# A change to a kernel

A Trainium2 kernel in Tile. Each change is traced through the code before it is run; then its result is given, and at the end why.

## The inputs

From the reference program:

~~~python
D_MODEL = 1024
BATCH = 1
SEQ = 1024
DEPTH = 1
GRID_W = 64
N_HEADS_A = 8
HEAD_DIM = 64
W_ATTN = N_HEADS_A * HEAD_DIM
WIN_H = 8
WIN_W = 16
N_BLOCKS_B = 8
BLOCK_W = 64
W_LRU = N_BLOCKS_B * BLOCK_W
CONV_W = 4
C_LRU = 8.0
SPLITS = (W_ATTN, W_ATTN, W_ATTN, W_ATTN, W_LRU, W_LRU, D_MODEL, D_MODEL)
D_IN = sum(SPLITS)
ALPHA = (2 * DEPTH) ** 0.25
BETA = (8 * DEPTH) ** -0.25
LN_EPS = 1e-5
kernel_name = "hybrid_natten_rglru_deepnorm_encoder"
_drawn_inputs = setup_inputs
def setup_inputs(seed: int = 0) -> dict:
    key = jax.random.key(seed)
    ks = jax.random.split(key, 16)
    f32 = jnp.float32
    D = D_MODEL
    x = jax.random.normal(ks[0], (BATCH, SEQ, D), f32)
    emb_ln_g = 1.0 + 0.01 * jax.random.normal(ks[1], (D,), f32)
    emb_ln_b = 0.01 * jax.random.normal(ks[2], (D,), f32)
    w_in = jax.random.normal(ks[3], (DEPTH, D, D_IN), f32) * D ** -0.5
    rpb = 0.1 * jax.random.normal(ks[4], (DEPTH, N_HEADS_A, 2 * WIN_H - 1, 2 * WIN_W - 1), f32)
    conv_w = jax.random.normal(ks[5], (DEPTH, CONV_W, W_LRU), f32) * CONV_W ** -0.5
    conv_b = 0.01 * jax.random.normal(ks[6], (DEPTH, W_LRU), f32)
    lru_gate_w = jax.random.normal(ks[7], (DEPTH, 2, 2, N_BLOCKS_B, BLOCK_W, BLOCK_W), f32) * BLOCK_W ** -0.5
    lru_gate_b = 0.01 * jax.random.normal(ks[8], (DEPTH, 2, 2, N_BLOCKS_B, BLOCK_W), f32)
    a_c = jax.random.uniform(ks[9], (DEPTH, 2, W_LRU), f32, 0.9, 0.999)
    a_base = a_c ** (1.0 / C_LRU)
    lru_lambda = jnp.log(a_base) - jnp.log1p(-a_base)
    w_branch_attn = jax.random.normal(ks[10], (DEPTH, W_ATTN, D), f32) * (W_ATTN ** -0.5) * BETA
    w_branch_lru = jax.random.normal(ks[11], (DEPTH, W_LRU, D), f32) * (W_LRU ** -0.5) * BETA
    b_merge = 0.01 * jax.random.normal(ks[12], (DEPTH, 2, D), f32)
    w_out = jax.random.normal(ks[13], (DEPTH, D, D), f32) * (D ** -0.5) * BETA
    ln_g = 1.0 + 0.01 * jax.random.normal(ks[14], (DEPTH, D), f32)
    ln_b = 0.01 * jax.random.normal(ks[15], (DEPTH, D), f32)
    return {"x": x, "emb_ln_g": emb_ln_g, "emb_ln_b": emb_ln_b, "w_in": w_in, "rpb": rpb,
            "conv_w": conv_w, "conv_b": conv_b, "lru_gate_w": lru_gate_w, "lru_gate_b": lru_gate_b,
            "lru_lambda": lru_lambda, "w_branch_attn": w_branch_attn, "w_branch_lru": w_branch_lru,
            "b_merge": b_merge, "w_out": w_out, "ln_g": ln_g, "ln_b": ln_b}
def setup_inputs(seed=0):
    import zlib
    import numpy as np
    out = dict(_drawn_inputs(seed))
    spreads = {}
    factors = {'emb_ln_g': 5.257,
     'emb_ln_b': 4.091,
     'rpb': 8.0,
     'conv_b': 5.943,
     'lru_gate_b': 64.0,
     'w_branch_attn': 3.997,
     'b_merge': 35.963,
     'ln_g': 33.115,
     'ln_b': 32.956}
    for name, (base, spread) in spreads.items():
        noise = np.random.default_rng([zlib.crc32(name.encode()), seed]).standard_normal(out[name].shape)
        drawn = base * np.exp(spread * noise) if base else spread * noise
        out[name] = __import__('jax').numpy.asarray(drawn.astype(out[name].dtype))
    for name, factor in factors.items():
        out[name] = (out[name] * factor).astype(out[name].dtype)
    return out
~~~

## The kernel

This version passes the check below. Parts that the changes do not touch are left out, as marked.

~~~python
import itertools
import math
from contextlib import ExitStack
import concourse.bass as bass
import concourse.tile as tile
from concourse import mybir
from concourse._compat import with_exitstack
from concourse.masks import make_identity
F32 = mybir.dt.float32
F32R = mybir.dt.float32r
AF = mybir.ActivationFunctionType
ALU = mybir.AluOpType
P = 128
S = 1024
D = 1024
NK = D // P
H = 8
DH = 64
GR, GC = 16, 64
NT = S // P
HALF = 512
ALPHA = 2.0 ** 0.25
EPS = 1e-5
TWICE = 4.0
C_LRU = 8.0
N_PAIR = 17
WARM = 18, 4, 6
CONV_AT = (14, 31, 52, 73)
# ... lines 29 to 35 stand in the diff
BLOCKS = (1, 0, 6, 4, 3, 2, 5, 7)
SCORES = (0, 1, 2, 5, 6, 7, 3, 4)
PV_LAG = 3
FILL = (16, 20, 20, 20, 20, 20, 20, 20, 12)
BIAS_W = 7 * P
SM_CW, SM_CB, SM_GB, SM_LAM, SM_BM, SM_LN, SM_N = 0, 16, 20, 36, 44, 60, 76
HALVES = ((slice(0, 64), slice(64, P)), (slice(64, P), slice(0, 64)))
TILES = [(slice(0, GR), slice(8 * i, 8 * i + 8)) for i in range(NT)]
def near(t):
    return range(max(t - 1, 0), min(t + 2, NT))
def tiled(ap, n):
    return ap[:, n * HALF:(n + 1) * HALF].rearrange("p (j r c) -> p j r c", r=GR, c=8)
def gridded(ap, n):
    return ap.rearrange("p (r j c) -> p j r c", r=GR, c=8)[:, 4 * n:4 * n + 4]
@with_exitstack
def encoder_kernel(ctx, tc, x, xt, gb1, gb, w_qk, w_v, w_s, w_ba, w_bb, w_gate, smalls, bias, w_out, out):
    nc = tc.nc
    V, A, G, PE, SP = nc.vector, nc.scalar, nc.gpsimd, nc.tensor, nc.sync
    def pool(name, side="left", **kw):
        return tc.alloc_tile_pool(name=name, bufs=1, side=side, reuse_waits="tile", **kw)
    ps0 = tc.alloc_tile_pool(name="ps0", bufs=4, space=bass.MemoryType.PSUM, reuse_waits="tile")
    psg = tc.alloc_tile_pool(name="psg", bufs=1, space=bass.MemoryType.PSUM, reuse_waits="tile")
    banks = [ps0]
    dram = tc.alloc_tile_pool(name="dram", bufs=1, space=bass.MemoryType.DRAM)
    cst = pool("cst")
    hb = pool("hb")
    wsp = pool("wsp")
    hts = [pool(f"ht{c}") for c in (4, 3, 1, 2)]
    hb12 = pool("hb12", "right")
    turns = []
    places = itertools.chain((0, 1, 2, 3, 0, 1, 3, 0, 3, 2, 1, 3, 2, 0, 1), itertools.cycle((2, 3, 0, 1)))
    def bank(name):
        if turns:
            return banks[0].tile([P, HALF], F32, tag=next(turns[0]), bufs=2, name=name)
        if banks[0] is ps0:
            return ps0.tile([P, HALF], F32, tag=f"b{next(places)}", bufs=1, name=name)
        return banks[0].tile([P, HALF], F32, tag="bank", name=name)
    h_d = dram.tile([NT, P, D], F32, name="h_d")
    v_d = dram.tile([4, P, NT, 4 * DH], F32, name="v_d")
    q_d = dram.tile([H // 2, P, 2, S], F32, name="q_d")
    k_d = dram.tile([H // 2, P, 2, S], F32, name="k_d")
    rs_d = dram.tile([H, NT, P], F32, name="rs_d")
    za_d = dram.tile([4, P, S], F32, name="za_d")
    zb_d = dram.tile([4, P, S], F32, name="zb_d")
# ... lines 80 to 95 stand in the diff
                for c in "hl"]
    B11 = pair(hb, [P, 4, HALF], "b11")
    B21 = pair(hb, [P, 4, HALF], "b21")
    B22 = pair(hb, [P, 4, HALF], "b22")
    B12 = pair(hb12, [P, 4, HALF], "b12")
    blocks = [[B11, B12], [B21, B22]]
    def lo_of(eng, lo, full, hi):
        eng.tensor_tensor(lo, full, hi.bitcast(F32), ALU.subtract)
    def mm3(o, ops, quantum=None, first=True, last=True):
        prods = [p for (lh, ll), (rh, rl) in ops for p in ((lh, rh), (ll, rh), (lh, rl))]
        for i, (a, b) in enumerate(prods):
            PE.matmul(o, a, b, start=first and i == 0, stop=last and i == len(prods) - 1,
                      skip_group_check=not (first and last))
            if quantum and i % quantum == quantum - 1:
                yield
    def run(gen):
        for _ in gen:
            pass
    OPS = ("a11", "a12", "s2", "s1", "s3", "s4", "a22")
    INTO = dict(s2="a11", s3="a11", a22="a11", s4="s1")
    wpl = pool("wpl", "right")
    ln = pool("ln", "right")
    order = tc.manual_schedule(engines={V.engine, A.engine, G.engine, SP.engine})
    order.__enter__()
    v_tags = [f"w{o}{c}" for o in OPS for c in "hl"] + ["a11", "a22"]
    wv = [[wsp.tile([P, HALF], F32R, tag=t, bufs=2 if t == "a22" else 1, name=f"wv{c}{k}")
           for k, t in enumerate(v_tags[8 * c:8 * c + 8])] for c in range(2)]
    gb_t = [[wsp.tile([P, HALF], F32, tag=f"s{2 * z + c + 1}", name=f"gb{z}{c}") for c in range(2)] for z in range(2)]
# ... lines 124 to 133 left out
    def qk_hi(m):
        qk_w[m] = pair(wpl, [P, NK, P], f"wqk{m}", tag="w", bufs=2)
        A.copy(qk_w[m][0][:], qk_s[m][:])
    def qk_lo(m):
        hi, lo = qk_w[m]
        lo_of(G, lo[:], qk_s.pop(m)[:], hi[:])
# ... lines 140 to 150 left out
    def load_wv(c):
        for part in ((0,), (1,)) if c == 0 else ((0, 1),):
            k = 2 * (c % 2) + part[0]
            SP.dma_start(wvs[c // 2][:, k:k + len(part), :], w_v[c][:, part[0]:part[-1] + 1])
    def wv_hi(k):
        A.copy(wv[0][k][:], wvs[k // 4][:, k % 4, :])
    def wv_lo(k):
        lo_of(G, wv[1][k][:], wvs[k // 4][:, k % 4, :], wv[0][k][:])
    def warm_up(n):
        for _ in range(n):
            PE.matmul(clock[:, :P], zero[:], zero[:], start=True, stop=True)
    gps = [[psg.tile([P, HALF], F32, name=f"gps{z}{c}") for c in range(2)] for z in range(2)]
    halves = [slice(c * HALF, (c + 1) * HALF) for c in range(2)]
    def gb_spread(z, c):
        for k in range(4):
            r = 8 * z + 4 * c + k
            PE.transpose(gps[z][c][:, k * P:(k + 1) * P], gb_col[:, r:r + 1].to_broadcast([P, P]), ident[:])
    def gb_copy(z, c):
        A.copy(gb_t[z][c][:], gps[z][c][:])
    def ln_stats(i):
        st, mv, e = (ln.tile([P, n], F32, tag=f"ln{n}{c}", bufs=2, name=f"ln{i}{c}")
                     for n, c in ((12, "t"), (2, "m"), (4, "e")))
        sts[i] = st, mv, e[:, 3:4], e[:, 0:3]
        sd, ve = sts[i][2:]
        for c in range(2):
            V.bn_stats(st[:, 6 * c:6 * c + 6], xs[i][:, halves[c]])
        V.bn_aggr(mv[:], st[:].rearrange("p (c s) -> p c s", c=2))
# ... lines 178 to 184 stand in the diff
    def ln_rstd(i):
        st, mv, sd, ve = sts[i]
        V.reciprocal(sd, sd)
        V.tensor_scalar(ve[:, 1:2], sd, sd, ve[:, 0:1], ALU.mult, ALU.mult)
        V.tensor_scalar(sd, ve[:, 1:2], 1.5, sd, ALU.add, ALU.mult)
    def ln_v(i, c):
        z, (st, mv, sd, ve), sl = xs[i], sts[i], halves[c]
        V.scalar_tensor_tensor(z[:, sl], z[:, sl], mv[:, 0:1], gps[0][c][:], ALU.subtract, ALU.mult)
        if c == 0:
            ln_rstd(i)
        V.scalar_tensor_tensor(z[:, sl], z[:, sl], sd, gps[1][c][:], ALU.mult, ALU.add)
    def ln_scale(i):
        z, (st, mv, sd, ve) = xs[i], sts[i]
        ln_rstd(i)
        V.tensor_scalar(ve[:, 2:3], mv[:, 0:1], -1.0, sd, ALU.mult, ALU.mult)
        A.activation(z[:], z[:], AF.Identity, bias=ve[:, 2:3], scale=sd)
    def ln_g(i):
        z = xs[i]
        for c in range(2):
            for w, op in enumerate((ALU.mult, ALU.add)):
                G.tensor_tensor(z[:, halves[c]], z[:, halves[c]], gb_t[w][c][:], op)
    def keep(i):
        SP.dma_start(h_d[i], xs[i][:])
    xts, bcs, bcp, both_xt = {}, {}, {}, [None]
    def load_xt(i):
        pl, tag = {4: (hts[3], "ht2h"), 5: (hts[0], "ht4h"), 7: (hts[0], "ht4l")}.get(i, (None, None))
        if pl:
# ... lines 212 to 217 left out
    def sts_rest(i):
        ln_rstd(i)
        st, mv, sd, ve = sts[i]
        V.tensor_scalar(kept[:, 2 * i - 8:2 * i - 7], mv[:, 0:1], -1.0, sd, ALU.mult, ALU.mult)
        V.tensor_copy(kept[:, 2 * i - 7:2 * i - 6], sd)
# ... lines 223 to 226 left out
    def spread_copy(i):
        bcs[i] = wsp.tile([P, 1, P], F32, tag=f"s{i - 3}", name=f"bc{i}")
        A.copy(bcs[i][:, 0], bcp[i][:, P:2 * P])
    def centred(i):
        for kk in range(2):
            t = xts[i][:, 4 * kk:4 * kk + 4, :]
            V.tensor_tensor(t, t, bcp[i][:, :P].unsqueeze(1).to_broadcast([P, 4, P]), ALU.subtract)
            G.tensor_tensor(t, t, bcs[i][:].to_broadcast([P, 4, P]), ALU.mult)
    def affine(i, *kks):
        for kk in kks or BOTH:
            tps[i, kk] = pst.tile([P, HALF], F32, tag="bank", name=f"tp{i}_{kk}")
            for k4 in range(4):
                k = 4 * kk + k4
                g, b = (sm[:, SM_LN + 8 * z + k:SM_LN + 8 * z + k + 1] for z in range(2))
                A.activation(tps[i, kk][:, k4 * P:(k4 + 1) * P], xts[i][:, k, :], AF.Identity, bias=b, scale=g)
            turn_hi(i, kk)
            if kk == 0:
                tag = ("a22", "a21", "a12", "a22")[i - 4]
                tt[i, 3] = wsp.tile([P, 4, P], F32, tag=tag, bufs=2 if tag == "a22" else 1, name=f"t3_{i}")[:]
                A.copy(tt[i, 3], tp4(i, 0))
# ... lines 247 to 252 left out
        for k4 in range(4):
            k = 4 * kk + k4
            PE.transpose(tp[:, k4 * P:(k4 + 1) * P], xs[i][:, k * P:(k + 1) * P], ident[:])
    def ti(i):
        return slice((i % 4) * P, (i % 4 + 1) * P)
    def tp4(i, kk):
        return tps[i, kk][:].rearrange("p (k t) -> p k t", k=4)
    def turn_hi(i, kk):
        A.copy(blocks[kk][i // 4][0][:, :, ti(i)], tp4(i, kk))
    def turn_lo(i, kk):
        hi, lo = blocks[kk][i // 4]
        lo_of(V, lo[:, :, ti(i)], tp4(i, kk), hi[:, :, ti(i)])
    Ts = {}
    tt = {}
    def f(t, i):
        return t[:, :, ti(i)].bitcast(F32)
    def t_full(i):
        t12 = ln.tile([P, 2, 4, P], F32, tag="x", bufs=5, name=f"t12_{i}")
        tt[i, 1], tt[i, 2] = t12[:, 0], t12[:, 1]
        t1, t2, t3 = (tt[i, c] for c in (1, 2, 3))
        u0, u1 = tp4(i, 0), tp4(i, 1)
        V.tensor_tensor(t1, u0, f(B11[0], i), ALU.subtract)
        V.tensor_tensor(t1, t1, f(B11[1], i), ALU.subtract)
        V.tensor_tensor(t2, u1, t1, ALU.subtract)
        V.tensor_tensor(t3, u1, t3, ALU.subtract)
    def t_last(i):
        t4 = tt[i, 4] = tt[i, 2]
        V.tensor_tensor(t4, f(B21[0], i), t4, ALU.subtract)
# ... lines 281 to 287 stand in the diff
    vos, vn = {}, {}
    def v_part(i, kind, ks):
        if i not in vos:
            vos[i], vn[i] = bank(f"v{i}"), 0
        for k in ks:
            a = blocks[k // 4][i // 4][kind == "a"][:, k % 4, ti(i)]
            PE.matmul(vos[i][:], a, wv[kind == "w"][k][:], start=vn[i] == 0, stop=vn[i] == 23)
            vn[i] += 1
    outs = {}
    def v_hi(i):
        vs = outs["v", i] = ln.tile([P, H, 2, DH], F32R, tag="vs", bufs=2, name=f"vs{i}")
        A.copy(vs[:, :, 0, :], vos[i][:].rearrange("p (h d) -> p h d", d=DH))
    def v_lo(i):
        vs = outs["v", i]
        lo_of(V, vs[:, :, 1, :], vos.pop(i)[:].rearrange("p (h d) -> p h d", d=DH), vs[:, :, 0, :])
    def v_store(i):
        SP.dma_start(v_d[:, :, i, :].rearrange("h p c -> p h c"),
                     outs.pop(("v", i))[:].rearrange("p (h e) z d -> p h (e z d)", e=2).bitcast(F32))
    qos = {}
    def q_part(m, n, cols=slice(0, HALF)):
        if (m, n) not in qos:
            qos[m, n] = bank(f"q{m}_{n}")
        run(mm3(qos[m, n][:, cols], [([t[:, 4 * kk + k, :] for t in qk_w[m]], [t[:, k, cols] for t in blocks[kk][n]])
                                     for kk in range(2) for k in range(4)]))
    def q_hi(m, n):
        qs = outs["q", m, n] = ln.tile([P, 2, HALF], F32R, tag="vs", bufs=2, name=f"q{m}{n}")
        A.activation(qs[:, 0, :], qos[m, n][:], AF.Copy, scale=0.125)
    def q_lo(m, n):
# ... lines 316 to 339 left out
    def s_hi(p, o):
        if p < N_PAIR:
            s_w[p, o] = pair(wsp, [P, 4, P], f"w{o}_{p}", tag="w" + o)
            (G.tensor_copy if p and o in HI_POOL else A.copy)(s_w[p, o][0][:], s_a[p, o])
    def s_lo(p, o):
        if p < N_PAIR:
            hi, lo = s_w[p, o]
            lo_of(G if p and o in LO_POOL else V, lo[:], s_a[p, o], hi[:])
# ... lines 348 to 363 left out
    A.copy(gb_col[:], clock[:, 256:272])
# ... lines 365 to 373 left out
    for ks in (slice(0, 2), slice(2, 4)):
        A.copy(B11[0][:, ks, ti(0)], tp4(0, 0)[:, ks])
# ... lines 376 to 445 left out
    def t_places(*cs):
        for c in cs:
            Ts[c] = pair(hts[(4, 3, 1, 2).index(c)], [P, 4, HALF], f"ht{c}", tag=f"ht{c}")
# ... lines 449 to 477 left out
    spread_copy(4)
    centred(4)
    qk_prep(1)
    stats_t(5)
    v_part(2, "a", KS)
    v_part(3, "h", KS)
    v_part(3, "w", K0)
    spread(5)
    spread_copy(5)
    stats_t(6)
    centred(5)
    v_hi(2)
    v_part(3, "w", K1)
    v_part(3, "a", K0)
    spread(6)
    spread_copy(6)
    affine(4, 0)
    ln_sums(7)
    centred(6)
    v_lo(2)
    v_store(2)
    affine(4, 1)
    sts_rest(7)
    v_part(3, "a", K1)
    v_hi(3)
    lows_t(4)
    v_lo(3)
# ... lines 505 to 510 stand in the diff
    q_hi(0, 0)
    q_lo(0, 0)
# ... lines 513 to 521 stand in the diff
    t_lo(5, 2, 1, 3)
    affine(6)
    q_hi(1, 0)
    q_lo(1, 0)
    q_store(1, 0)
    affine(7)
    lows_t(6)
    t_full(6)
    s_load(0, "a11", "a12")
    for i in (4, 5):
        for kind in "hwa":
            v_part(i, kind, KS)
    v_hi(4)
    v_hi(5)
    t_hi(6, 2, 1, 3)
    t_lo(6, 2, 1, 3)
    s_load(0, "a21", "a22")
    v_lo(4)
    v_store(4)
    s_load(1, "a21")
    v_lo(5)
    v_store(5)
    lows_t(7)
    t_full(7)
    for kind in "hwa":
        v_part(6, kind, KS)
    v_hi(6)
    v_lo(6)
    v_store(6)
    t_hi(7, 2, 1, 3)
    t_lo(7, 2, 1, 3)
    s_load(1, "a12")
    s_sum(0, "s1", "s2", "s3", "s4")
    for kind in "hwa":
        v_part(7, kind, KS)
    v_hi(7)
    v_lo(7)
    s_load(1, "a11")
    v_store(7)
    for o in OPS[:3]:
        s_hi(0, o)
        s_lo(0, o)
    q_part(0, 1)
    for o in OPS[3:5]:
        s_hi(0, o)
        s_lo(0, o)
    q_hi(0, 1)
    q_lo(0, 1)
    q_store(0, 1)
    s_load(1, "a22")
    q_part(1, 1)
    for o in OPS[5:]:
        s_hi(0, o)
# ... lines 575 to 603 stand in the diff
        V.tensor_scalar(t0[:], lam, -1.0, None, ALU.mult)
        V.tensor_tensor(t0[:], lam, t0[:], ALU.min)
        A.activation(t0[:], t0[:], AF.Exp)
        yield
        V.tensor_scalar(t1[:], t0[:], 2.0, None, ALU.add)
        V.reciprocal(t1[:], t1[:])
        V.tensor_tensor(t0[:], t0[:], t1[:], ALU.mult)
        V.tensor_tensor(t1[:], t0[:], t0[:], ALU.mult)
        V.tensor_scalar(t2[:], t1[:], 1.0 / 21.0, 1.0 / 19.0, ALU.mult, ALU.add)
        yield
        for n in (17, 15, 13, 11, 9, 7, 5, 3, 1):
            V.tensor_tensor(t2[:], t2[:], t1[:], ALU.mult)
            V.tensor_scalar(t2[:], t2[:], 1.0 / n, None, ALU.add)
            if n in (13, 7, 1):
                yield
        V.tensor_tensor(t2[:], t2[:], t0[:], ALU.mult)
        V.tensor_scalar(t0[:], lam, -1.0, 0.0, ALU.mult, ALU.max)
        V.scalar_tensor_tensor(t0[:], t2[:], 2.0, t0[:], ALU.mult, ALU.add)
        V.tensor_scalar(sp[:], t0[:], C_LRU, None, ALU.mult)
        V.tensor_scalar(nsp[:], t0[:], -C_LRU, None, ALU.mult)
        yield
# ... lines 625 to 631 stand in the diff
        def consume(mi, n, add, o):
            dst = gridded(ups[m0 + mi][:, 2:2 + S], n)
            if add is None:
                A.copy(dst, tiled(o[:], 0))
            else:
                V.tensor_tensor(dst, tiled(add[:], 0), tiled(o[:], 0), ALU.add)
            return []
        return consume
    def take_zg(dst, m0, name, col=None):
        def consume(mi, n, add, o, c=None):
            c = o if c is None else c
            if add is not None:
                V.tensor_tensor(c[:], add[:], o[:], ALU.add)
            z = ev.tile([P, HALF], F32, tag="z", bufs=5, name=f"{name}{m0}{mi}{n}")
            def squash():
                bias = {} if col is None else dict(bias=smh[:, col + m0 + mi:col + m0 + mi + 1])
                A.activation(z[:], c[:], AF.Tanh, scale=0.5, **bias)
            def store():
                if col is None:
                    V.scalar_tensor_tensor(z[:], z[:], 1.0, c[:], ALU.add, ALU.mult)
                SP.dma_start(dst[m0 + mi][:, n * HALF:(n + 1) * HALF], z[:])
            return [squash, store]
        return consume
    def take_q():
        def consume(mi, n, add, o, c=None):
            c = o if c is None else c
            if add is not None:
                V.tensor_tensor(c[:], add[:], o[:], ALU.add)
            t = lru.tile([P, 2, HALF], F32R, tag=("us0", "r", "i", "us1")[2 * mi + n], name=f"q2{mi}{n}")
# ... lines 661 to 667 left out
    def take_k(m0):
        def consume(mi, n, add, o, c=None):
# ... lines 670 to 672 left out
            tag, w = ("uc", S) if (mi, n) == (1, 1) else ("up", S + 3)
            t = lru.tile([P, w], F32R, tag=tag, bufs=2, name=f"k{m0}{mi}{n}")
            hi, lo = t[:, :HALF], t[:, HALF:S]
            def high():
                A.copy(hi, c[:])
            def store():
                lo_of(V, lo, c[:], hi)
                SP.dma_start(k_d[m0 + mi][:, :, halves[n]], t[:, :S].rearrange("p (z f) -> p z f", z=2).bitcast(F32))
# ... lines 681 to 685 left out
    def conv_stage(t, slot):
        cw = SM_CW + 4 * t
        def begin():
            uc = lru.tile([P, S], F32, tag="uc", bufs=2, name=f"uc{t}")
# ... lines 690 to 692 left out
            A.activation(uc[:], ups[t][:, 0:S], AF.Identity, bias=sm[:, SM_CB + t:SM_CB + t + 1], scale=sm[:, cw:cw + 1])
        def tap(j):
            uc = ucs[t][0]
            V.scalar_tensor_tensor(uc[:], ups[t][:, j:j + S], sm[:, cw + j:cw + j + 1], uc[:], ALU.mult, ALU.add)
        def split(b):
            uc, us = ucs[t][:2]
            own, other = HALVES[b]
            us[b] = lru.tile([P, S], F32R, tag=f"us{b}", name=f"us{t}_{b}")
            A.copy(us[b][own], uc[own])
# ... lines 702 to 705 left out
        def weights():
            gw = ucs[t][2] = pair(lru, [P, 4, P], f"gw{t}", tag="gw")
            A.copy(gw[0][:], ucs[t][3][:])
        def weights_lo():
            hi, lo = ucs[t][2]
            lo_of(G, lo[:], ucs[t][3][:], hi[:])
# ... lines 712 to 720 left out
    def gate_stage(t, d, slot):
        g = {}
        def gates(b):
            uc, us, gw, _ = ucs[t]
            if b == 0:
                for c in "ria":
                    g[c] = lru.tile([P, S], F32, tag=c, name=f"{c}{t}_{d}")
            o = psd.tile([P, 2, HALF], F32, tag="gates", name=f"g{t}{d}{b}")
            for n in range(2):
                for z, w in enumerate(gw):
                    PE.matmul(o[:, n, :], w[:, 2 * d + b, :], us[b][:, n * HALF:(n + 1) * HALF], start=z == 0, stop=z == 1)
            g["o"] = o[:].rearrange("p n f -> p (n f)")
        def sigmoid(b, c):
            own, other = HALVES[b]
            src = own if c == "r" else other
            col = SM_GB + (d * 2 + b) * 4 + t
            A.activation(g[c][own], g["o"][src], AF.Sigmoid, bias=sm[src, col:col + 1])
        def gated_input():
            G.tensor_tensor(g["i"][:], g["i"][:], ucs[t][0][:], ALU.mult)
        def decay():
            A.activation(g["a"][:], g["r"][:], AF.Exp, scale=nsp[:, d * 4 + t:d * 4 + t + 1])
        def growth():
            w = g["w"] = lru.tile([P, S], F32, tag="wh", bufs=2, name=f"w{t}_{d}")
            A.activation(w[:], g["r"][:], AF.Tanh, scale=sp[:, d * 4 + t:d * 4 + t + 1])
        def square():
            A.activation(g["r"][:], g["a"][:], AF.Square)
        def left():
            V.scalar_tensor_tensor(g["w"][:], g["r"][:], 1.0, g["w"][:], ALU.add, ALU.mult)
# ... lines 749 to 755 stand in the diff
            G.tensor_tensor(g["w"][:], g["i"][:], g["w"][:], ALU.mult)
        def scan():
            st = -1 if d else 1
            w = g["w"]
            V.tensor_tensor_scan(w[:, ::st], g["a"][:, ::st], w[:, ::st], 0.0, ALU.mult, ALU.add)
            if d == 0:
                hsum[t] = w
        def fetch():
            for n in range(2):
                zs = g["out", n] = ev.tile([P, HALF], F32, tag="z", bufs=5, name=f"zs{t}_{n}")
                SP.dma_start(zs[:], zb_d[t][:, n * HALF:(n + 1) * HALF])
        def total():
            V.tensor_tensor(hsum[t][:], g["w"][:], hsum[t][:], ALU.add)
        def gated(n):
            zs = g["out", n]
            V.tensor_tensor(tiled(zs[:], 0), gridded(hsum[t][:], n), tiled(zs[:], 0), ALU.mult)
            SP.dma_start(yb_d[t][:, n * HALF:(n + 1) * HALF], zs[:])
        for b in range(2):
            at(slot + 2 * b, 1, lambda b=b: gates(b))
            for c in "ri":
                at(slot + 2 * b + 1, 1, lambda b=b, c=c: sigmoid(b, c))
        at(slot + 4, 0, gated_input)
        at(slot + 4, 1, decay)
        at(slot + 5, 1, growth)
        at(slot + 6, 1, square)
        at(slot + 7, 1, left)
        at(slot + 8, 1, root)
# ... lines 783 to 791 left out
    def late_pools():
        lru.release()
        late["wb"] = pool("wb", "right")
        late["ybp"] = pool("ybp", "right")
        late["yb"] = pair(late["ybp"], [P, 4, S], "yb")
# ... lines 797 to 799 left out
    def yb_hi(t):
        hi, lo = late["yb"]
        A.copy(hi[:, t, :], lo[:, t, :].bitcast(F32))
# ... lines 803 to 809 left out
    def b_split(which, j, eng=None):
        if j < NK:
            st = b_w[which, j]
            hi, lo = b_w[which, j] = pair(late["wb"], [P, 4, P], f"wb{which}{j}", tag="wb", bufs=2)
            if eng is A:
                A.copy(hi[:], st[:])
            else:
                G.tensor_copy(hi[:], st[:])
            lo_of(G, lo[:], st[:], hi[:])
# ... lines 819 to 825 left out
    def load_q(h):
        hd = late["hd" if h % 2 else "hd0"]
        q = hd.tile([P, S], F32R, tag="qs", name=f"qs{h}")
        bt = hd.tile([P, BIAS_W], F32, tag="bias", name=f"bias{h}")
        SP.dma_start(q[:].bitcast(F32), q_d[h // 2][HALVES[h % 2][0]].rearrange("p z s -> (p z) s"))
        SP.dma_start(bt[:], bias[h])
        heads[h] = q, bt
    def load_k(h):
        k = late["hd"].tile([P, 2, S], F32R, tag="ks", bufs=2, name=f"ks{h}")
        SP.dma_start(k[:].rearrange("p z s -> p (z s)").bitcast(F32),
                     k_d[h // 2][HALVES[h % 2][0]].rearrange("p z s -> p (z s)").unsqueeze(1).to_broadcast([DH, 2, 2 * S]))
# ... lines 837 to 842 left out
        return lambda: take_zg(ga_d, 2 * j, "ga", 0)
    def gates_b(j):
        return lambda: take_zg(gb_d, 2 * j, "gb", 8)
    takes = [take_q, lambda: take_u(0), lambda: take_zg(zb_d, 0, "zb"), lambda: take_zg(za_d, 0, "za"), gates_a(0), gates_a(1),
             lambda: take_u(2), gates_b(0), lambda: take_zg(zb_d, 2, "zb"), gates_a(2), gates_b(1),
             lambda: take_k(0), gates_a(3), lambda: take_k(2), lambda: take_zg(za_d, 2, "za"), gates_b(2), gates_b(3)]
    ln_row, hw = [], {}
    def gains_in():
        for z in range(2):
            t = lru.tile([P, D], F32, tag="wh", bufs=2, name=f"ln_row{z}")
            SP.dma_start(t[:], gb1[:, z].broadcast_to([P, D]))
            ln_row.append(t)
    def tokens_in(i, tag):
        hw[i] = lru.tile([P, D], F32, tag=tag, bufs=2 if tag == "uc" else 1, name=f"hw{i}")
        SP.dma_start(hw[i][:], x[i])
    def tokens_scaled(i):
        n = 2 * i - 8
        A.activation(hw[i][:], hw[i][:], AF.Identity, bias=kept[:, n:n + 1], scale=kept[:, n + 1:n + 2])
    def tokens_gained(i, z, c):
        t = hw[i][:, halves[c]]
        G.tensor_tensor(t, t, ln_row[z][:, halves[c]], (ALU.mult, ALU.add)[z])
    def tokens_out(i):
        SP.dma_start(h_d[i], hw[i][:])
    for i, tag, (s0, s1, later) in zip(range(4, NT), ("a", "uc", "r", "a"), TOKENS_AT):
        at(s0, 1, lambda i=i, tag=tag: tokens_in(i, tag))
        at(s1, 1, lambda i=i: tokens_scaled(i))
        for slot, (c, z) in zip(later, itertools.product(BOTH, BOTH)):
            at(slot, 1, lambda i=i, z=z, c=c: tokens_gained(i, z, c))
# ... lines 871 to 877 stand in the diff
    for n, slot in enumerate(GATE_AT):
        gate_stage(n // 2, n % 2, slot)
    at(LATE_AT[0], 1, late_pools)
    at(LATE_AT[0] + 1, 1, lambda: b_load(1, 1))
    at(LATE_AT[0] + 2, 1, lambda: b_split(1, 0))
    at(LATE_AT[0] + 7, 1, lambda: b_split(1, 1))
    for t, slot in enumerate(LATE_AT[1:]):
        at(slot, 1, lambda t=t: yb_load(t))
        at(slot + 2, 1, lambda t=t: yb_hi(t))
        at(slot + 3, 0, lambda t=t: yb_lo(t))
    at(HEAD_AT, 1, head_pool)
    at(HEAD_AT, 1, lambda: load_k(0))
    at(HEAD_AT, 1, lambda: load_head(1))
    at(HEAD_AT - 3, 1, head_start)
    RHS = dict(a11=B11, s2=T2, s3=T3, s1=T1, a12=B21, a22=T4, s4=B22)
    ue, ub, takers = {}, {}, {}
    def evacuate(p, k):
        if p < 0:
            return []
        bk, take = ub[p], takers[p]
        def u(c):
            ue[c] = ev.tile([P, HALF], F32, tag=f"u{c}", name=f"u{c}_{p}")
            return ue[c][:]
        x = bk["a11"]
        if k == 0:
            A.copy(u(1), x[:])
        elif k == 1:
            return take(0, 0, ue[1], bk["a12"])
        elif k == 2:
            A.copy(u(2), x[:])
        elif k == 3:
            A.copy(u(3), bk["s1"][:])
# ... lines 910 to 956 left out
    for slot in range(7 * N_PAIR + 4):
# ... lines 958 to 981 left out
        for f in todo.pop((slot, 1), ()):
            f()
        if p == N_PAIR:
            ending(k)
    assert not todo
    banks[0].release()
    psd.release()
    pst = tc.alloc_tile_pool(name="pst", bufs=1, space=bass.MemoryType.PSUM, reuse_waits="tile")
    yb = late["yb"]
    yap = pool("yap")
    ya = [{(k, n): yap.tile([P, HALF], F32R, tag=f"y{z}{k}{n}", name=f"ya{z}{k}{n}") for k in range(4) for n in BOTH}
          for z in BOTH]
    at0 = pool("at0")
    acc = [pst.tile([P, HALF], F32, tag=f"acc{g}", name=f"acc{g}") for g in range(2)]
    probs = [[at0.tile([P, P * len(near(t))], F32, name=f"p{z}_{t}") for t in range(NT)] for z in range(2)]
    vvs, sums, scs, tps, pts, attns, rsb, gates = {}, {}, {}, {}, {}, {}, {}, {}
    def load_v(hp):
        if hp < 4:
            vvs[hp] = at0.tile([P, NT, 2, 2 * DH], F32R, tag="vv", bufs=2, name=f"vv{hp}")
            SP.dma_start(vvs[hp][:].rearrange("p b e c -> p b (e c)").bitcast(F32), v_d[hp])
    def score(h, t):
        q, k, _ = heads[h]
        keys = slice(near(t).start * P, near(t).stop * P)
        o = scs[h, t] = pst.tile([P, HALF], F32, tag="s", bufs=2, name=f"s{h}_{t}")
        for z in range(2):
            PE.matmul(o[:, :P * len(near(t))], q[:, t * P:(t + 1) * P], k[:, z, keys], start=z == 0, stop=z == 1)
    def biased(h, t):
# ... lines 1009 to 1015 stand in the diff
                               accum_out=sums[h][0][:, t:t + 1])
    def exped(h, t):
        w = P * len(near(t))
        A.activation(probs[h % 2][t][:], scs.pop((h, t))[:, :w], AF.Exp, bias=sums[h][0][:, t:t + 1], scale=-1.0,
                     accum_out=sums[h][1][:, t:t + 1])
    def turned(h, b):
        tp = tps[h, b] = pst.tile([P, HALF], F32, tag="tp", bufs=2, name=f"pt{h}_{b}")
        for n, t in enumerate(near(b)):
            z = near(t).index(b)
            PE.transpose(tp[:, n * P:(n + 1) * P], probs[h % 2][t][:, z * P:(z + 1) * P], ident[:])
    def span(b):
        return slice(0, P * len(near(b)))
    def turned_hi(h, b):
        pt = pts[h, b] = pair(at0, [P, 3 * P], f"pt{h}_{b}", tag="pt", bufs=5)
        A.copy(pt[0][:, span(b)], tps[h, b][:, :P * len(near(b))])
    def turned_lo(h, b):
        pt = pts[h, b]
        lo_of(V, pt[1][:, span(b)], tps.pop((h, b))[:, :P * len(near(b))], pt[0][:, span(b)])
    def values(h, b):
        lo, hi = P * near(b).start, P * near(b).stop
        for z, pt in enumerate(pts[h, b]):
            for n in ((1,) if b > 4 else (0,) if b < 3 or b == 4 else BOTH):
                cut(h, b, n, z, pt, max(lo, n * HALF), min(hi, (n + 1) * HALF))
            if b == 3:
                cut(h, 4, 1, z, pts[h, 4][z], HALF, HALF + 256)
        for c in (() if b == 4 else (3, 4) if b == 3 else (b,)):
            del pts[h, c]
# ... lines 1043 to 1046 left out
    def finish_a(h, g):
        rsb["t", g] = ev.tile([P, HALF], F32, tag=f"u{1 + g}", name=f"pvt{h}_{g}")
        A.copy(rsb["t", g][0:64], acc[g][64:128, :])
    def finish_v(h, g):
        hp, e = divmod(h, 2)
        if hp not in attns:
            attns[hp] = at0.tile([P, S], F32, tag="attn", name=f"attn{hp}")
        V.tensor_tensor(attns[hp][64 * e:64 * e + 64, g * HALF:(g + 1) * HALF], acc[g][0:64, :], rsb["t", g][0:64], ALU.add)
    def sums_inverted(h):
        V.reciprocal(sums[h][1][:], sums[h][1][:])
    def sums_turned(h, tp):
        sums[h].append(tp)
        PE.transpose(tp[0:NT, 3 * P:], sums[h][1][:], ident[:])
    def sums_out(h):
        r = at0.tile([NT, P], F32, tag="rs", bufs=2, name=f"rs{h}")
        A.copy(r[:], sums[h][2][0:NT, 3 * P:])
        SP.dma_start(rs_d[h], r[:])
    def sums_in(h):
        hp, e = divmod(h, 2)
        if e == 0:
            rsb[hp] = at0.tile([P, S], F32, tag="rsb", name=f"rsb{hp}")
        row = rs_d[h].rearrange("t q -> (t q)").rearrange("(o f) -> o f", o=1)
        SP.dma_start(rsb[hp][64 * e:64 * e + 64, :], row.broadcast_to([64, S]))
    def load_za(hp):
        gates[hp] = at0.tile([P, S], F32, tag="za", name=f"za{hp}")
        SP.dma_start(gates[hp][:], za_d[hp])
    def gate(hp, n):
        G.tensor_tensor(gates[hp][:, halves[n]], gates[hp][:, halves[n]], rsb[hp][:, halves[n]], ALU.mult)
    def gated(h, n):
        hp = h // 2
        at_, (hi, lo) = attns[hp][:, halves[n]], [t[hp, n][:] for t in ya]
        G.tensor_tensor(at_, at_, gates[hp][:, halves[n]], ALU.mult)
        G.tensor_copy(hi, at_)
        lo_of(G, lo, at_, hi)
    def last_half(g):
        h, hp = H - 1, H // 2 - 1
        def product(n):
            at_ = attns[hp][:, halves[n]]
            V.tensor_tensor(at_, at_, gates[hp][:, halves[n]], ALU.mult)
            A.copy(ya[0][hp, n][:], at_)
# ... lines 1087 to 1107 left out
    for unit in range(-NT, H * NT + PV_LAG):
        h, c = divmod(unit, NT)
        before, b = divmod(unit - 1, NT)
        pv, pb = divmod(unit - PV_LAG, NT)
# ... lines 1112 to 1154 left out
        want = sum(FILL[:h + 1]) + FILL[min(h + 1, H)] * (c + 1) // NT
        while filled < want and next(fill, True) is None:
            filled += 1
        if unit == H * NT:
# ... lines 1159 to 1172 left out
    assert filled == sum(FILL)
# ... lines 1174 to 1183 left out
    def high(o, c, src, pl, tag, **kw):
        t = hi[o, c] = place((o, "h", c), pl, tag, **kw)
        A.copy(t[:], src)
# ... lines 1187 to 1197 left out
    def split(slot):
        j, n = divmod(slot, 2)
        c, o, m = j % 4, got[slot], late["m", j, n]
        if n == 0:
            name = ("a11", "a12")[j // 4]
            high(name, c, o[:], ap, f"{name}h{c}")
            A.copy(m[:], o[:])
        elif j >= 4:
            high("a22", c, o[:], late["mp"], f"m{j}1")
    def split_lo(slot):
        j, n = divmod(slot, 2)
        c = j % 4
        if j < 4 and n:
            t = raw["s3", c] = place(("s3", c), ap, f"s3l{c}", F32)
            minus(t[:], late["m", c, 0][:], late["m", c, 1][:], G)
            return
        name = (("a11",), ("a12", "a22"))[j // 4][n]
        if name == "a12":
            low(name, c, late["m", j, 0][:], ap, f"{name}l{c}", G)
# ... lines 1217 to 1229 left out
    for unit in range(H * NT + PV_LAG, H * NT + PV_LAG + 3):
# ... lines 1231 to 1233 left out
    for slot in range(16):
# ... lines 1235 to 1242 left out
    def t1(c):
        t = raw["t1", c] = place(("t1", c), wop, f"t1{c}", F32)
        minus(t[:], raw["b12", c][:], raw["b11", c][:], G)
    def t2(c):
        t = raw["t2", c] = place(("t2", c), yap, f"y0{c}1", F32)
        minus(t[:], raw["b22", c][:], raw["t1", c][:], G)
    def t3(c):
        t = raw["t3", c] = raw["b12", c]
        minus(t[:], raw["b22", c][:], t[:], G)
    def t4(c):
        t = raw["t4", c] = raw["b21", c]
        minus(t[:], t[:], raw["t2", c][:])
# ... lines 1255 to 1257 left out
    def w_low(o, c, full, *home):
        homes[o, c] = spare.pop()
        spare.append(home)
        low(o, c, full[:], *homes[o, c], G)
# ... lines 1262 to 1268 left out
    for c in range(4):
# ... lines 1270 to 1274 left out
        job(2 * c + 3, t1, c)
# ... lines 1276 to 1278 left out
        jobs[16].insert(c, lambda c=c: low("b21", c, raw["b21", c][:], yap, f"y1{c}1", G))
        job(16 + c, lambda c: z_load(c, 0, 0, ev, "z", bufs=5), c)
        job(17, gb_load, c // 2, c % 2)
        job(17, t2, c)
        job(18 + c, t4, c)
        job(17 + c, lambda c: w_high("t2", c, yap, f"y1{c}0"), c)
        job(18 + c, lambda c: w_low("t2", c, raw["t2", c], yap, f"y0{c}1"), c)
        job(18 + c, lambda c: high("s1", c, late["m", c, 1][:], yap, f"y0{c}0"), c)
        job(19 + c, lambda c: w_high("t1", c, ev, *((f"u{c + 1}",) if c < 3 else ("z",)), **({} if c < 3 else dict(bufs=5))), c)
        job(20 + c, lambda c: w_low("s1", c, late["m", c, 1], late["mp"], f"m{c}1"), c)
        job(10 + c, t3, c)
        job(21 + c, lambda c: z_load(c, 0, 1, ap, f"a11l{c}"), c)
        job(22 + c, lambda c: w_high("b22", c, wop, f"b11h{c}"), c)
        job(22 + c, lambda c: w_low("t1", c, raw["t1", c], wop, f"t1{c}"), c)
        job(26 + c, lambda c: w_low("b22", c, raw["b22", c], wop, f"b22{c}"), c)
        job(25 + c, lambda c: w_high("t3", c, ap, f"a11h{c}"), c)
        job(25 + c, lambda c: z_load(c, 1, 1, ap, f"a12h{c}"), c)
        job(25 + c, lambda c: high("s3", c, raw["s3", c][:], ap, f"s3h{c}"), c)
        job(27 + c, lambda c: low("s3", c, raw["s3", c][:], *((ap, f"s3l{c - 1}") if c else (wop, "spare3"))), c)
        job(26 + c, lambda c: w_high("t4", c, *homes["b11", c]), c)
        job(25 + c, lambda c: z_load(c, 1, 0, ap, f"a12l{c}"), c)
    for o, home in (("t3", "b12"), ("t4", "b21")):
        for c in range(4):
            job(30, lambda o, home, c: w_low(o, c, raw[o, c], wop, f"{home}{c}"), o, home, c)
    zp, banksX, banksW, stats = None, {}, {}, {}
    def small(name, n, tag, bufs):
        return zp.tile([P, n], F32, tag=tag, bufs=bufs, name=name)
    def seen(p, r, n, src):
        pieces = [slice(0, 256), slice(256, HALF)] if (p, r) == (3, 1) else [slice(0, HALF)]
        if (p, r) not in stats:
            stats[p, r] = small(f"st{p}{r}", 12 * len(pieces), f"st{len(pieces)}", 7)
        st = stats[p, r]
        for c, part in enumerate(pieces):
            c += n * len(pieces)
# ... lines 1313 to 1319 stand in the diff
        else:
            V.tensor_scalar(ve[:, 0:1], mv[:, 1:2], EPS * TWICE * TWICE, -0.5, ALU.add, ALU.mult)
        next(other, None)
        V.reciprocal(sd[:], sd[:])
        next(other, None)
        V.tensor_scalar(ve[:, 1:2], sd[:], sd[:], ve[:, 0:1], ALU.mult, ALU.mult)
        next(other, None)
        V.tensor_scalar(sd[:], ve[:, 1:2], 1.5, sd[:], ALU.add, ALU.mult)
        for _ in other:
            pass
        return sd, ve
    def mean_var(p, r):
        mv = small(f"mv{p}{r}", 2, "mv", 2)
        V.bn_aggr(mv[:], stats[p, r][:].rearrange("p (c s) -> p c s", s=6))
        return mv
    late_pieces = slice(0, 256), slice(256, HALF)
    def last_piece(c):
        part, o = late_pieces[c], late["y", c]
        V.tensor_tensor(banksW[3][:, part], zs[3, 1, 0][:, part], o[:, :256], ALU.add)
        for _ in range(3):
            yield
        V.bn_stats(stats[3, 1][:, 6 * c:6 * c + 6], banksW[3][:, part])
    def finished(p, r):
        mv = mean_var(p, r)
        sd, ve = newton(mv, f"{p}{r}", last_piece(0) if (p, r) == (2, 1) else iter(()), A)
        A.activation(ve[:, 1:2], ve[:, 2:3], AF.Copy, scale=sd[:])
        def normal(dst, n, part=slice(0, HALF)):
            A.activation(dst[:, part], zs[p, r, n][:, part], AF.Identity, bias=ve[:, 1:2], scale=sd[:])
        def scaled_on(n, *ops, part=slice(0, HALF)):
            z = zs[p, r, n][:, part]
            for c in ops:
                G.tensor_tensor(z, z, gbs[c, n][:, part], (ALU.mult, ALU.add)[c])
# ... lines 1352 to 1384 left out
    for (p, r), slot in IN_BANK.items():
        job(slot, finished_in_bank, p, r)
    def begun(z, o):
        V.scalar_tensor_tensor(z[:], z[:], ALPHA * TWICE, o[:], ALU.mult, ALU.add)
# ... lines 1389 to 1412 left out
    FIRST = [("a11", "b11"), ("a12", "b21"), ("s2", "t2")]
    REST = [("s1", 0), ("s1", 1), ("s4", 0), ("s4", 1), ("s1", 2), ("s3", 0), ("s4", 2), ("a22", 0), ("s1", 3), ("s3", 1),
            ("s4", 3), ("a22", 1), ("s3", 2), ("s3", 3), ("a22", 2), ("a22", 3)]
    OTHER = dict(s1="t1", s4="b22", s3="t3", a22="t4")
# ... lines 1417 to 1428 left out
    for slot in range(16 + len(plan)):
        j, n = divmod(slot, 2)
        if slot == 2:
            at0.release()
# ... lines 1433 to 1436 left out
        if slot == 16:
            zp = pool("zp")
            eps_h = zp.tile([P, 1], F32, name="eps_h")
            G.memset(eps_h[:], -0.5 * EPS * TWICE * TWICE)
# ... lines 1441 to 1470 left out
    mv = mean_var(p, 1)
    def scaled():
        late["right"][0]()
        for n, part in pieces:
            o = (w, x)[n][:, part]
            V.scalar_tensor_tensor(o, o, mv[:, 0:1], gbs[0, n][:, part], ALU.subtract, ALU.mult)
            yield
    sd, ve = newton(mv, "last", scaled())
    for n, part in pieces[2:] + pieces[:2]:
        z = zs[p, 1, n]
        V.scalar_tensor_tensor(z[:, part], (w, x)[n][:, part], sd[:], gbs[1, n][:, part], ALU.mult, ALU.add)
# ... lines 1482 to 1484 left out
    for pl in (zp, ap, yap, late["mp"], cst, wop, late["wb"], ev, dram, pst):
# ... lines 1486 to 1501 left out
def kernel(**inputs):
# ... lines 1503 to 1525 left out
    bias = np.full((H, P, BIAS_W), -1e30, f)
    bias[:, ok] = g["rpb"][0][:, dr[ok], dc[ok]]
# ... lines 1528 to 1530 left out
    args = {
# ... lines 1532 to 1542 left out
        "bias": bias,
# ... lines 1544 to 1551 left out
    o = nc.dram_tensor("out_0_dram", (NT, P, D), F32, kind="ExternalOutput").ap()
# ... lines 1553 to 1560 left out
    return res.reshape(1, S, D)
~~~

## The check

Each version is built for the chip and then run in the instruction-level simulator with its race detector on. The run must end, and the outputs must be finite and agree with the reference within bounds. A version can fail by a data race, a semaphore race, a deadlock, NaN or inf, wrong values, a read of memory that it has not written, or a refusal by the build. The simulator fills memory that was never written with NaN and refuses most reads of bytes that still belong to an earlier tile. Tile gives a tile its slot at its first write; tiles of one tag take their slots in the order in which the code first writes them, while other ready work may be reordered; a deadlock over slots is found when the kernel is built. The race detector takes semaphore waits and drains, with what follows from them, as order. Queue order serves between TensorE's matmuls and transposes, except in the row-tile case below; on another engine it does not order a compute instruction's write after an earlier compute instruction's read, whatever the distance. It also counts as data races, when nothing orders them, two engines on one PSUM bank and 32-partition quadrant, reads included; two matmuls from different row tiles of one tiling mode into one bank and quadrant; and two Pool instructions in which different Q7 cores both read or both write the same 16 partitions, the cores being counted from each operand's start partition. A wait on an engine's compute instruction covers its earlier compute instructions. Most reads of SBUF or PSUM bytes last written under another tensor's name are refused, padding included.

## Change 1, to the kernel above

~~~diff
--- before.py
+++ after.py
@@ -29,7 +29,8 @@
 GATE_AT = (21, 31, 42, 52, 63, 73, 84, 94)
 LATE_AT = (109, 109, 110, 111, 112)
 HEAD_AT = 116
-TOKENS_AT = ((1, 3, (4, 5, 6, 7)), (2, 5, (7, 8, 10, 11)), (10, 12, (12, 13, 14, 15)), (9, 14, (18, 19, 20, 22)))
+TOKENS_AT = ((1, 3, (4, 5, 6, 7)), (2, 5, (8, 9, 10, 11)), (9, 12, (16, 17, 18, 19)), (9, 11, (12, 13, 14, 15)))
+RATES_AT = (1, 2, 3, 4, 6, 7)
 LO_POOL = ("a11", "a22")
 HI_POOL = ("a12", "s2", "s1", "s3", "s4")
 U_PAIRS = (1, 6)
@@ -80,16 +81,16 @@
     yb_d = dram.tile([4, P, S], F32, name="yb_d")
     ga_d = dram.tile([NK, P, S], F32, name="ga_d")
     gb_d = dram.tile([NK, P, S], F32, name="gb_d")
+    few = cst.tile([P, 8], F32, name="few")
+    eps_t, eps_z, warm = (few[:, c:c + 1] for c in range(3))
+    smh = cst.tile([P, 16], F32, name="smh")
     ident = cst.tile([P, P], F32, name="ident")
     make_identity(nc, ident[:])
-    eps_t = cst.tile([P, 1], F32, name="eps_t")
-    V.memset(eps_t[:], EPS)
-    eps_z = cst.tile([P, 1], F32, name="eps_z")
-    V.memset(eps_z[:], EPS * TWICE * TWICE)
-    smh = cst.tile([P, 16], F32, name="smh")
+    V.memset(eps_t, EPS)
+    V.memset(eps_z, EPS * TWICE * TWICE)
+    A.activation(warm, eps_t, AF.Sqrt)
     kept = cst.tile([P, 8], F32, name="kept")
-    warm = cst.tile([P, 1], F32, name="warm")
-    A.activation(warm[:], eps_t[:], AF.Sqrt)
+    sp, nsp, t0, t1, t2 = (cst.tile([P, 8], F32, name=f"sp{c}") for c in range(5))
     sm = cst.tile([P, SM_N], F32, name="sm")
     def pair(pl, shape, name, **kw):
         return [pl.tile(shape, F32R, name=f"{name}_{c}", **({**kw, "tag": kw["tag"] + c} if "tag" in kw else kw))
@@ -178,7 +179,7 @@
         V.tensor_scalar(ve[:, 0:1], mv[:, 1:2], EPS, -0.5, ALU.add, ALU.mult)
     def ln_root(i):
         st, mv, sd, ve = sts[i]
-        A.activation(sd, mv[:, 1:2], AF.Sqrt, bias=eps_t[:])
+        A.activation(sd, mv[:, 1:2], AF.Sqrt, bias=eps_t)
     def ln_sums(i):
         ln_stats(i)
         ln_root(i)
@@ -281,7 +282,7 @@
         V.tensor_tensor(t4, t4, f(B21[1], i), ALU.add)
     def t_hi(i, *cs):
         for c in cs:
-            (G.tensor_copy if i == 5 and c < 4 or (i, c) == (7, 4) else A.copy)(Ts[c][0][:, :, ti(i)], tt[i, c])
+            (G.tensor_copy if (i < 6) == (c < 4) else A.copy)(Ts[c][0][:, :, ti(i)], tt[i, c])
     def t_lo(i, *cs):
         for c in cs:
             lo_of(G, Ts[c][1][:, :, ti(i)], tt[i, c], Ts[c][0][:, :, ti(i)])
@@ -505,6 +506,9 @@
     v_store(3)
     q_part(0, 0, slice(256, HALF))
     t_full(4)
+    t_places(1, 2, 3)
+    t_hi(4, 2, 1, 3)
+    t_lo(4, 2, 1, 3)
     affine(5)
     q_part(1, 0)
     spread(7)
@@ -513,9 +517,6 @@
     q_store(0, 0)
     spread_copy(7)
     centred(7)
-    t_places(1, 2, 3)
-    t_hi(4, 2, 1, 3)
-    t_lo(4, 2, 1, 3)
     lows_t(5)
     t_full(5)
     t_hi(5, 2, 1, 3)
@@ -575,29 +576,23 @@
         s_lo(0, o)
     t_places(4)
     T1, T2, T3, T4 = (Ts[c] for c in (1, 2, 3, 4))
-    t_last(4)
-    t_hi(4, 4)
-    t_last(5)
-    t_hi(5, 4)
-    t_last(6)
-    t_last(7)
-    t_hi(6, 4)
+    for i in (4, 5):
+        t_last(i)
+        t_hi(i, 4)
     q_hi(1, 1)
     q_lo(1, 1)
     q_store(1, 1)
-    for i in (4, 5, 6):
+    for i in (6, 7):
+        t_last(i)
+        t_hi(i, 4)
+    for i in range(4, 8):
         t_lo(i, 4)
-    t_hi(7, 4)
-    t_lo(7, 4)
     for pl in (ln, wpl, hb12, pst, ps0):
         pl.release()
     psd = tc.alloc_tile_pool(name="psd", bufs=1, space=bass.MemoryType.PSUM, reuse_waits="tile")
     banks[0] = tc.alloc_tile_pool(name="ps6", bufs=6, space=bass.MemoryType.PSUM, reuse_waits="tile")
     ev = pool("ev", "right")
     lru = pool("lru", "right")
-    sp = lru.tile([P, 8], F32, name="sp")
-    nsp = lru.tile([P, 8], F32, name="nsp")
-    t0, t1, t2 = (lru.tile([P, 8], F32, name=f"sp{c}") for c in range(3))
     lam = sm[:, SM_LAM:SM_LAM + 8]
     def decay_rates():
         V.tensor_scalar(smh[:], sm[:, SM_BM:SM_BM + 16], 0.5, None, ALU.mult)
@@ -625,7 +620,7 @@
     ups, ucs, hsum = {}, {}, {}
     def take_u(m0):
         for m in (m0, m0 + 1):
-            up = lru.tile([P, S + 3], F32, tag="up", bufs=2, name=f"up{m}")
+            up = lru.tile([P, S + 32], F32, tag="up", bufs=2, name=f"up{m}")
             V.memset(up[:, 0:2], 0.0)
             V.memset(up[:, S + 2:S + 3], 0.0)
             ups[m] = up
@@ -749,7 +744,7 @@
         def root():
             A.activation(g["w"][:], g["w"][:], AF.Sqrt)
         def tables():
-            A.activation(warm[:], eps_t[:], AF.Sigmoid)
+            A.activation(warm, eps_t, AF.Sigmoid)
         def inputs():
             first = S - 1 if d else 0
             V.memset(g["w"][:, first:first + 1], 1.0)
@@ -871,7 +866,7 @@
         at(later[-1] + 1, 1, lambda i=i: tokens_out(i))
     at(TOKENS_AT[0][0], 1, gains_in)
     rates = decay_rates()
-    for slot in range(8, 14):
+    for slot in RATES_AT:
         at(slot, 1, lambda: next(rates))
     for t, slot in enumerate(CONV_AT):
         conv_stage(t, slot)
@@ -1009,7 +1004,7 @@
         w = P * len(near(t))
         b0 = 0 if t == 0 else 5 * P if t == NT - 1 else 2 * P
         if h not in sums:
-            sums[h] = [at0.tile([P, NT], F32, tag=f"sum{c}", bufs=2, name=f"sum{c}{h}") for c in "ms"]
+            sums[h] = [at0.tile([P, 2 * NT], F32, tag=f"sum{c}", bufs=2, name=f"sum{c}{h}")[:, :NT] for c in "ms"]
         o = scs.pop((h, t))
         s = scs[h, t] = at0.tile([P, 3 * P], F32, tag="sc", bufs=2, name=f"sc{h}_{t}")
         V.tensor_tensor_reduce(s[:, :w], o[:, :w], heads[h][2][:, b0:b0 + w], -1.0, 3.0e38, ALU.add, ALU.min,
@@ -1313,7 +1308,7 @@
             V.bn_stats(st[:, 6 * c:6 * c + 6], src[:, part])
     def newton(mv, name, other, eng=V):
         sd, ve = small(f"sd{name}", 1, "sd", 2), small(f"ve{name}", 3, "ve", 2)
-        A.activation(sd[:], mv[:, 1:2], AF.Sqrt, bias=eps_z[:])
+        A.activation(sd[:], mv[:, 1:2], AF.Sqrt, bias=eps_z)
         if eng is A:
             A.activation(ve[:, 0:1], mv[:, 1:2], AF.Identity, bias=eps_h[:], scale=-0.5)
             A.activation(ve[:, 2:3], mv[:, 0:1], AF.Copy, scale=-1.0)
~~~

### Trace

1. Hunks in order.
   - `TOKENS_AT` moves the slots of hw5, hw6 and hw7 (tags `uc`, `r`, `a`). `RATES_AT` replaces `range(8, 14)`.
   - `few` [P,8] in `cst` replaces the tiles `eps_t`, `eps_z` and `warm`. `smh` moves up. `sp, nsp, t0, t1, t2` move from `lru` to `cst`.
   - `ln_root`, `newton` and `tables` drop `[:]`.
   - `t_hi` changes which engine copies.
   - `t_places(1, 2, 3)`, `t_hi(4, ...)` and `t_lo(4, ...)` move ahead of `affine(5)`.
   - The t4 tail is reordered.
   - `up` goes from S+3 to S+32 columns.
   - The `sum` tiles go from NT to 2*NT columns, cut back to NT.
   - The rates loop follows `RATES_AT`.

2. `few`. Column 0 is written by `V.memset(eps_t, EPS)`, column 1 by the second memset, and column 2 by `A.activation(warm, eps_t, AF.Sqrt)`. Could a reader meet an unwritten column? Every printed reader names column 0 or 1, and columns 3 to 7 have no printed reader. The activation stands after both memsets, so its read of column 0 becomes a tracked cross-engine dependency. Input and output are different columns of one tile, a legal [P,1] operand each. Bias through an AP `eps_t` of shape [P,1] is the form that `eps_t[:]` gave.

3. `sp..t2` in `cst`. Five names `sp0` to `sp4` are live together in a bufs=1 pool. Would they share a slot? The old three-tile comprehension in `lru` had distinct names and no tag and all three were live at once. The same form with five names gives five slots. The writer of `t0` is the first rates step. `sp` and `nsp` are written in the last step and first read by `decay` and `growth` at slots 25 and 26. `cst` is released in the final loop, after all of them.

4. Rates. The yields are one after `Exp`, one after the 1/21 line, three in the loop (n = 13, 7, 1) and one at the end: six. `RATES_AT` has six entries, so no `StopIteration`, and the final writes to `sp` and `nsp` run at slot 7. `smh` is now written at slot 1, before any gate pair. `sm` is an early load that `affine` already reads.

5. Tokens. hw4 (`a`): in 1, scaled 3, gained 4..7, out 8. hw7 (`a`, bufs 1): in 9, scaled 11, gained 12..15, out 16. The SP write of hw7 waits on the out-DMA of slot 8, which precedes it on SP, so no cycle. hw5 (`uc`, bufs 2): in 2, scaled 5, gained 8..11, out 12. `conv_stage(0)` starts at 14 and has a second `uc` slot besides.

6. hw6 (`r`, bufs 1): in 9 (was 10), scaled 12, gained 16..19, out 20 (was 16). The other users of `r` are the q tile of (mi, n) = (0, 1) and the gate tile `r`. The gate tile's first write is the sigmoid at slot 22, after the out at 20. Can the q tile straddle slot 9? If its store were coded after slot 9, SP would hold the hw6 load waiting on a later SP store, a deadlock. `INTO` sends `s2` into the `a11` bank, so the copy `A.copy(u(1), x[:])` must fall between product 0 and product 2 of its own pair; evacuation therefore trails by about one slot. `s4` is product 5 and its sum completes (0, 1), which puts the take near slot 6. Two follow-up closures put the store near 8. The exact calls stand in left-out lines; printed structure places the tile before slot 9 with small room.

7. `ln_row` (`wh`, bufs 2) is last read at slot 19, earlier than the old 22. `growth` takes `wh` from 26. In each token, scaled precedes gained, and each multiply (z=0) precedes its add (z=1), since `product(BOTH, BOTH)` gives (c, z) = (0,0), (0,1), (1,0), (1,1).

8. `t_hi`. The condition `(i < 6) == (c < 4)` gives Pool for i=4,5 with c=1,2,3 and for i=6,7 with c=4; the rest go to ScalarE. Does Pool touch PSUM? The Trainium skill's PSUM page says GpSimd cannot access it. Sources: `tt[i,1]` and `tt[i,2]` are halves of an `ln` tile, `tt[i,3]` a `wsp` tile, `tt[i,4] = tt[i,2]`. All are SBUF, and so are the `hts` destinations. All start at partition 0, so Q7 core k owns the same 16 partitions in each instruction, and the high copy feeding `lo_of(G, ...)` has its read tracked by Tile.

9. The early `t_hi(4, 2, 1, 3)`. Ts[2] high takes tag `ht2h`, which held xts[4]. Its last printed readers are in `affine(4, 1)`, before `t_full(4)`, so that slot can be freed by earlier code. xts[5] and xts[7] lie in `ht4h` and `ht4l`, and `t_places(4)` is still late. xts[6]'s home is left out, but `affine(6)` follows the moved block in both versions, so a home in ht1..ht3 would already have blocked the old order. Between old and new positions lie `affine(5)`, `q_part(1, 0)`, `spread(7)`, the q evacuation, `spread_copy(7)` and `centred(7)`; none reads an ht1..ht3 tile in printed lines. `t_full(4)` writes t1, t2, t3 just ahead. On Pool the block waits only for `t_full(4)` on VectorE, whose inputs come from earlier code. No cycle.

10. Tail. `t_last(i)` overwrites `tt[i, 2]` in place. Its earlier readers, `t_hi(i, 2)` and `t_lo(i, 2)`, are traced well before, giving tracked write-after-read waits. Trip i=4: VectorE, then ScalarE copy. Trip i=7: VectorE after `q_lo(1, 1)`, Pool copy. The four `t_lo` follow all copies. The five-deep `x` tag holds four tiles. `ln.release()` comes after the last reader.

11. `up`. Columns 0..1, 2..1025 and 1026 are written; taps read at most j+S = 1027 columns. Columns 1027..1055 are never read. `take_k` shares the tag at 1027 columns and stores only `t[:, :S]`.

12. `sum` tiles. The slice keeps [P, 8]; `accum_out` writes column t for t=0..7, and `sums_inverted` and `sums_turned` read exactly those eight. The transpose output stays at NT rows, matching `tp[0:NT, 3 * P:]`.

13. Space, with 32-byte padding: `cst` is −64+160 = +96 B; `lru` is −160 + 2*(4224−4128) = +32 B; `at0` is 4*32 = +128 B. Peak growth is 224 B per partition. The total cannot be formed from printed lines, so this remains a small build risk.

14. Weighing. No fault is established. The riskiest new access is the hw6 load into `r` at slot 9; the `INTO` order of step 6 is what places the q tile ahead of it. Next comes the 224 B growth. The forecast is that the version passes.

Verdict before the run: it passes the check (chance of passing: 83 in 100).

### Result

The version passed the check.

## Why change 1 passed

A near version deadlocked:

~~~text
DeadlockException: Deadlock detected!
Tile q201_1220 (needed by I-1255, InstActivation from kernel.py::657) is waiting for a slot of tag 'r' of pool 'lru' (bufs=1); all of that tag's slots are held by hw6_1155.
If the tiles on a line above must be live at the same time, raise bufs= for their tag or give some of them another tag.
  line 1548, in kernel: with tile.TileContext(nc, schedule_with_timeline_sim=True) as tc:
~~~

From that version to this one:

~~~diff
--- before.py
+++ after.py
@@ -30,5 +30,5 @@
 LATE_AT = (109, 109, 110, 111, 112)
 HEAD_AT = 116
-TOKENS_AT = ((1, 3, (4, 5, 6, 7)), (2, 5, (8, 9, 10, 11)), (3, 8, (12, 13, 14, 15)), (10, 13, (16, 17, 18, 19)))
+TOKENS_AT = ((1, 3, (4, 5, 6, 7)), (2, 5, (8, 9, 10, 11)), (9, 12, (16, 17, 18, 19)), (9, 11, (12, 13, 14, 15)))
 RATES_AT = (1, 2, 3, 4, 6, 7)
 LO_POOL = ("a11", "a22")
@@ -283,5 +283,5 @@
     def t_hi(i, *cs):
         for c in cs:
-            (G.tensor_copy if i < 6 and c < 4 else A.copy)(Ts[c][0][:, :, ti(i)], tt[i, c])
+            (G.tensor_copy if (i < 6) == (c < 4) else A.copy)(Ts[c][0][:, :, ti(i)], tt[i, c])
     def t_lo(i, *cs):
         for c in cs:
~~~

Tag `r` of pool `lru` has one slot, shared by a q tile, a token tile and later the gates' `r` tile. In `take_q` the tag list gives `q201` (mi = 0, n = 1) the tag `r`. The third entry of `TOKENS_AT` belongs to token 6, whose tile `hw6` also uses `r`.

In the near version that entry is `(3, 8, (12, 13, 14, 15))`. `hw6` takes the slot at slot 3, and its last reader, `tokens_out`, comes at 16. The message says that `q201`'s activation waits for that slot. Likely the cycle is closed by the fixed ScalarE order: `tokens_scaled(6)` at slot 8 is queued behind the blocked `q201` activation, so `hw6` can never be read and released.

Here the entry is `(9, 12, (16, 17, 18, 19))`. `q201` is written and stored first, `hw6` then lives from 9 to 20, and the gate tile's first write is at 22. The rule is from the message and the code: a one-slot tag serves its tiles in code order, so each tile's users must be able to finish before the next tile's first write.

The other edited line, the engine choice in `t_hi`, touches no `lru` tile.

On a chip. No chip run of this version is shown, and a pass in the simulator leaves that open.

The trace in hindsight. Step 6 decided it: it named the q tile of (mi, n) = (0, 1), its tag `r` and the load at slot 9. Its imagined cycle was the mirror of the real one, with the q store coded after the load. The near version shows the load coded ahead of the q tile, and the step's placement of the q tile before slot 9 closes both. That placement, "near slot 6" and "near 8", is an estimate over left-out evacuation lines.

The recount holds: six yields, `hw6` out at 20, gate `r` at 22, `ln_row` last read at 19, and +96, +32 and +128 B, so a peak growth of 224 B.

The pass settles the open doubts: the space in step 13, the unseen home of xts[6] in step 9, and the slot order in step 6.

To carry over. When a load is moved to an earlier slot in a fixed schedule, list every tile of its tag in code order with first write and last reader; with bufs=1, no other tile's first write may fall between the load and its last reader where that reader, or work that it depends on, is queued behind that write.
